# A change to a kernel

A Trainium2 kernel in raw Bass. Each change is traced through the code before it is run; then its result is given, and at the end why.

## The inputs

From the reference program:

~~~python
D_MODEL = 1024
BATCH = 1
SEQ = 1024
DEPTH = 1
HEAD_DIM = 64
CONV_WIDTH = D_MODEL // 2
CONV_K = 3
N_Q_HEADS = (D_MODEL // 2) // HEAD_DIM
N_KV_HEADS = 2
Q_PER_KV = N_Q_HEADS // N_KV_HEADS
ATTN_WIDTH = N_Q_HEADS * HEAD_DIM
KV_WIDTH = N_KV_HEADS * HEAD_DIM
MIX_WIDTH = CONV_WIDTH + ATTN_WIDTH
IN_WIDTH = 3 * CONV_WIDTH + ATTN_WIDTH + 2 * KV_WIDTH
WINDOW = 128
BLOCK = 128
N_BUCKETS = 32
MAX_DISTANCE = 128
N_EXPERTS = 32
TOP_K = 4
D_FF = D_MODEL
SWIGLU_LIMIT = 7.0
SWIGLU_ALPHA = 1.702
MOE_BLOCK = 128
EPS = 1e-5
kernel_name = "hymba_conv_swa_sink_t5_moe_block"
_drawn_inputs = setup_inputs
def setup_inputs(seed: int = 0) -> dict:
    key = jax.random.key(seed)
    ks = jax.random.split(key, 20)
    f32 = jnp.float32
    nrm = lambda k, shape, s: jax.random.normal(k, shape, f32) * s
    return {
        "x": nrm(ks[0], (BATCH, SEQ, D_MODEL), 1.0),
        "norm_mix": 1.0 + nrm(ks[1], (DEPTH, D_MODEL), 0.02),
        "w_in": nrm(ks[2], (DEPTH, D_MODEL, IN_WIDTH), D_MODEL ** -0.5),
        "b_in": nrm(ks[3], (DEPTH, IN_WIDTH), 0.02),
        "conv_w": nrm(ks[4], (DEPTH, CONV_K, CONV_WIDTH), CONV_K ** -0.5),
        "q_norm": 1.0 + nrm(ks[5], (DEPTH, HEAD_DIM), 0.02),
        "k_norm": 1.0 + nrm(ks[6], (DEPTH, HEAD_DIM), 0.02),
        "sinks": nrm(ks[7], (DEPTH, N_Q_HEADS), 1.0),
        "rel_bias": nrm(ks[8], (N_BUCKETS, N_Q_HEADS), 0.1),
        "out_norm_conv": 1.0 + nrm(ks[9], (DEPTH, CONV_WIDTH), 0.02),
        "out_norm_attn": 1.0 + nrm(ks[10], (DEPTH, ATTN_WIDTH), 0.02),
        "w_out": nrm(ks[11], (DEPTH, MIX_WIDTH, D_MODEL), MIX_WIDTH ** -0.5),
        "b_out": nrm(ks[12], (DEPTH, D_MODEL), 0.02),
        "norm_ffn": 1.0 + nrm(ks[13], (DEPTH, D_MODEL), 0.02),
        "w_router": nrm(ks[14], (DEPTH, D_MODEL, N_EXPERTS), D_MODEL ** -0.5),
        "b_router": nrm(ks[15], (DEPTH, N_EXPERTS), 0.01),
        "w1": nrm(ks[16], (DEPTH, N_EXPERTS, D_MODEL, 2 * D_FF), D_MODEL ** -0.5),
        "b1": nrm(ks[17], (DEPTH, N_EXPERTS, 2 * D_FF), 0.02),
        "w2": nrm(ks[18], (DEPTH, N_EXPERTS, D_FF, D_MODEL), D_FF ** -0.5),
        "b2": nrm(ks[19], (DEPTH, N_EXPERTS, D_MODEL), 0.02),
    }
def setup_inputs(seed=0):
    import zlib
    import numpy as np
    out = dict(_drawn_inputs(seed))
    spreads = {}
    factors = {'sinks': 5.325, 'b1': 6.852, 'b2': 7.921}
    for name, (base, spread) in spreads.items():
        noise = np.random.default_rng([zlib.crc32(name.encode()), seed]).standard_normal(out[name].shape)
        drawn = base * np.exp(spread * noise) if base else spread * noise
        out[name] = __import__('jax').numpy.asarray(drawn.astype(out[name].dtype))
    for name, factor in factors.items():
        out[name] = (out[name] * factor).astype(out[name].dtype)
    return out
~~~

## The kernel

This version passes the check below. Parts that the changes do not touch are left out, as marked.

~~~python
from contextlib import ExitStack
import numpy as np
import concourse.bass as bass
from concourse import mybir
ALU = mybir.AluOpType
ACT = mybir.ActivationFunctionType
F32 = mybir.dt.float32
BF16 = mybir.dt.bfloat16
I32 = mybir.dt.int32
U32 = mybir.dt.uint32
AX_X = mybir.AxisListType.X
P = 128
D = 1024
S = 1024
NB = S // P
KD = D // P
CW = 512
# ... lines 18 to 31 left out
ALPHA = 1.702
EPS = 1e-5
MASKED = -1e30
CAP = 256
SIZE_STEP = 8
SIZES = tuple(range(P, 209, SIZE_STEP)) + (CAP,)
PIECES = 12
P1 = 8
LOADS = PIECES // 2
PW = 256
# ... lines 42 to 47 stand in the diff
C_EXPERT = C_HOT - 1
C_MASK = C_HOT + REL_W
C_FLIP = C_MASK + REL_W
C_W = C_FLIP + P
def constants():
# ... lines 53 to 56 left out
    c[:, C_IOTA:C_IOTA + CAP] = np.arange(CAP)
# ... lines 58 to 74 left out
    def __init__(self, sem, unit=1, credit=0):
        self.sem, self.unit, self.credit = sem, unit, credit
# ... lines 77 to 81 left out
        self.sem, self.per, self.n = sem, per, 0
# ... lines 83 to 93 left out
def mixer(nc, x_rows, out_rows, h2_rows, rel_rows, norm_mix, w_in, b_in, conv_w, q_norm, k_norm, sinks,
          rel_bias, out_norm_conv, out_norm_attn, w_out, b_out, norm_ffn, w_router, b_router, const,
          cst, picked, gates, before):
    ident = cst[:, C_ID:C_ID + P]
    with ExitStack() as ctx:
        def sb(name, shape, dt=F32):
            return ctx.enter_context(nc.sbuf_tensor(name, shape, dt))
# ... lines 101 to 103 left out
        def sem(name):
            all_sems.append(ctx.enter_context(nc.semaphore(name)))
            return all_sems[-1]
        credited = []
        def event(name, unit=1, credit=0):
            e = Event(sem(name), unit, credit)
            if credit:
                credited.append(e)
            return e
# ... lines 113 to 160 left out
        small = sb("small", [P, 160])
# ... lines 162 to 208 left out
        x_turned = [event("x_turned_a"), event("x_turned_b")]
# ... lines 210 to 287 left out
        def wait(eng, e, t):
            eng.wait_ge(e.sem, e.of(t))
        @block.sync
        def _(sp):
# ... lines 292 to 301 left out
            def load_conv_w(c):
                for j in range(3):
                    first = j * CW + c * P
                    sp.dma_start(w_in_sb[:, :, first:first + P], w_rows[:, :, first:first + P]).then_inc(conv_w_loaded[c], 16)
# ... lines 306 to 314 left out
            def load_block(n, rows):
                wait(sp, x_normed, n)
                sp.dma_start(x_in[:], rows).then_inc(x_loaded.sem, 16)
# ... lines 318 to 325 left out
        def _(pool):
# ... lines 327 to 352 left out
            def one_block(t, more):
# ... lines 354 to 357 left out
                nc.gpsimd.tensor_tensor(bias_all[:, :, 0:P], bias_prev[:],
                                        cst[:, C_ONES:C_ONES + P].unsqueeze(1).broadcast_to([P, NH, P]),
                                        ALU.mult).then_inc(bias_switched.sem, 1)
# ... lines 361 to 364 left out
                nc.gpsimd.tensor_tensor(conv_s[:], conv_y[:], conv_g_col.unsqueeze(2).broadcast_to([P, CC, P]),
                                        ALU.mult).then_inc(conv_scaled.sem, 1)
# ... lines 367 to 379 left out
        def _(act):
            def prepare(n):
# ... lines 382 to 384 left out
                nc.scalar.activation(xn[:], x_in[:], ACT.Copy, scale=rstd_x).then_inc(x_normed.sem, 1)
# ... lines 386 to 398 left out
            nc.scalar.activation(q_scale_col[:], q_norm_col, ACT.Copy, scale=HD ** -0.5).then_inc(scale_made, 1)
# ... lines 400 to 402 left out
            def one_block(t, more):
# ... lines 404 to 410 left out
                nc.scalar.activation(qT[:].rearrange("p h q -> p (h q)"), ps_s[:, 0:512],
                                     ACT.Copy, scale=q_scale_col[:]).then_inc(qT_ready.sem, 1)
# ... lines 413 to 445 left out
        def _(dve):
# ... lines 447 to 451 left out
            def read_hT(n, i):
                wait(dve, x_turned[i], n)
                nc.vector.tensor_tensor(hT[:, 4 * i:4 * i + 4, :],
                                        ps_c[:, i, :].rearrange("p (k q) -> p k q", k=4),
                                        norm_mix_col[:, 4 * i:4 * i + 4].unsqueeze(2).broadcast_to([P, 4, P]),
                                        ALU.mult).then_inc(hT_ready[i].sem, 1)
# ... lines 458 to 482 left out
            def gate_input(t, c):
                wait(dve, conv_done[c], t)
                wait(dve, u_ready[c], t)
                nc.vector.scalar_tensor_tensor(out=conv_x[:, c, 2:], in0=ps_c[:, c % 2, P:2 * P],
                                               scalar=b_in_col[:, CC + c:CC + c + 1], in1=conv_u[:, c % 2, :],
                                               op0=ALU.add, op1=ALU.mult).then_inc(gated[c].sem, 1)
            def add_taps(t, c):
# ... lines 490 to 495 left out
                nc.vector.scalar_tensor_tensor(
                    out=conv_t[:, 2, :], in0=conv_x[:, c, 0:P], scalar=conv_w_col[:, 0, c:c + 1],
                    in1=conv_t[:, 1, :], op0=ALU.mult, op1=ALU.add).then_inc(tapped[c].sem, 1)
            def gate_output(t, c):
                wait(dve, tapped[c], t)
                nc.vector.scalar_tensor_tensor(out=conv_y[:, c, :], in0=ps_c[:, c % 2, 0:P], scalar=b_in_col[:, c:c + 1],
                                               in1=conv_t[:, 2, :], op0=ALU.add, op1=ALU.mult).then_inc(conv_out[c].sem, 1)
# ... lines 503 to 509 left out
            def find_top(t, i):
# ... lines 511 to 513 left out
                nc.vector.tensor_scalar(neg_top[:, part], top[:, part], -1.0, None,
                                        ALU.mult).then_inc(neg_ready[i].sem, 1)
# ... lines 516 to 537 left out
            def one_block(t, more):
# ... lines 539 to 574 left out
                nc.vector.tensor_tensor(attn[:].rearrange("p (h d) -> p h d", d=HD),
                                        ps_c[:, 0, :].rearrange("p (h d) -> p h d", d=HD),
                                        rdenom.unsqueeze(2).broadcast_to([P, NH, HD]), ALU.mult).then_inc(attn_ready.sem, 1)
# ... lines 578 to 581 left out
                nc.vector.tensor_tensor(attnT[:], ps_c[:, 1, :].rearrange("p (c q) -> p c q", c=CC),
                                        attn_g_col.unsqueeze(2).broadcast_to([P, CC, P]),
                                        ALU.mult).then_inc(attnT_ready.sem, 1)
# ... lines 585 to 597 left out
                nc.vector.scalar_tensor_tensor(out=x1[:], in0=ps_s[:, D:2 * D], scalar=rstd_ca[:, 1:2],
                                               in1=x1[:], op0=ALU.mult, op1=ALU.add).then_inc(x1_ready.sem, 1)
# ... lines 600 to 604 left out
                nc.vector.scalar_tensor_tensor(out=h2[:], in0=x1[:], scalar=rstd_f, in1=norm_ffn_row[:],
                                               op0=ALU.mult, op1=ALU.mult).then_inc(h2_ready.sem, 1)
# ... lines 607 to 614 left out
                nc.vector.tensor_scalar(neg_best, best[:, 0:1], -1.0, None, ALU.mult).then_inc(best_ready.sem, 1)
# ... lines 616 to 627 left out
                then_wait(t, nc.vector.tensor_scalar(gate4, exp4, rsum4, None, ALU.mult))
# ... lines 629 to 637 left out
        def _(pe):
            def turn_x(n, i):
                for k in range(4 * i, 4 * i + 4):
                    last = pe.transpose(ps_c[:, i, (k % 4) * P:(k % 4 + 1) * P], xn[:, k * P:(k + 1) * P], ident)
                last.then_inc(x_turned[i].sem, 1)
# ... lines 643 to 653 left out
            def project_conv(t, c, parts=range(3)):
                pe.wait_ge(conv_w_loaded[c], 48)
                for j in parts:
                    for k in range(KD):
                        first = j * CW + c * P
# ... lines 659 to 681 left out
            pe.transpose(ps_s[:, 512:554], vector_rows, ident[0:42, 0:42]).then_inc(vectors_turned, 1)
# ... lines 683 to 693 left out
            def one_block(t, more):
# ... lines 695 to 735 left out
                for n in range(2):
# ... lines 737 to 739 left out
                    if n == 0:
                        wait(pe, attn_ready, t)
                        wait(pe, conv_out[3], t)
                        for c in range(CC):
                            turned = pe.transpose(ps_c[:, 1, c * P:(c + 1) * P], attn[:, c * P:(c + 1) * P], ident)
                        turned.then_inc(attn_turned.sem, 1)
                last.then_inc(conv_mixed.sem, 1)
                if more:
                    wait(pe, x_normed, t + 1)
                    turn_x(t + 1, 0)
# ... lines 750 to 755 left out
                if more:
                    turn_x(t + 1, 1)
                    project_q(t + 1)
                wait(pe, h2_ready, t)
                for i in range(2):
                    for k in range(4 * i, 4 * i + 4):
                        last = pe.transpose(ps_s[:, k * P:(k + 1) * P], h2[:, k * P:(k + 1) * P], ident)
# ... lines 763 to 766 left out
                for k in range(KD):
                    if k % 4 == 0:
                        wait(pe, h2T_ready[k // 4], t)
                    last = pe.matmul(ps_route, h2T[:, k, :], w_router_sb[:, k, :], start=(k == 0), stop=(k == KD - 1))
                last.then_inc(routed.sem, 1)
            with pe.Fori(0, NB - 1) as t:
                one_block(t, True)
            one_block(NB - 1, False)
def experts(nc, h2_rows, out_rows, w1, b1, w2, b2, cst, picked, gates, before):
    ident = cst[:, C_ID:C_ID + P]
# ... lines 777 to 783 stand in the diff
        def ps(name, shape):
            return ctx.enter_context(nc.psum_tensor(name, shape, F32))
        def sem(name):
            return ctx.enter_context(nc.semaphore(name))
        credited = []
        def event(name, unit=1, credit=0):
            e = Event(sem(name), unit, credit)
            if credit:
                credited.append(e)
            return e
        def wait(eng, e, t):
            eng.wait_ge(e.sem, e.of(t))
        w_slot = sb("w_slot", [P, LOADS, KD, 2 * PW])
        b1T = sb("b1T", [P, 2 * P1, NE])
        b2T = sb("b2T", [P, KD, NE])
        b1_cur = sb("b1_cur", [P, 2 * P1])
        b2_cur = sb("b2_cur", [P, KD])
# ... lines 801 to 809 left out
        iota_b = sb("iota_b", [P, CAP], BF16)
        place_cur = sb("place_cur", [P, NB])
        token = sb("token", [P, NB])
        match = sb("match", [P, NB, CAP], BF16)
# ... lines 814 to 817 left out
        gate_cur = sb("gate_cur", [P, 2])
        idx_cur = sb("idx_cur", [P, 2], I32)
        x_got = sb("x_got", [P, 2, D])
        xT = sb("xT", [P, KD, CAP])
        glu = sb("glu", [P, 3, CAP])
# ... lines 823 to 829 stand in the diff
        carrier = sb("carrier", [P, 3])
        counts = sb("counts", [P, NE])
# ... lines 832 to 838 left out
        limits = sb("limits", [P, 2, last_size])
        fields = sb("fields", [P, 3])
        reached = sb("reached", [P, 2, len(SIZES)])
        order_key = sb("order_key", [P, 1])
        order_rank = sb("order_rank", [P, 1])
        earlier = sb("earlier", [P, P])
        order = sb("order", [P, P])
        ends = sb("ends", [1, len(SIZES)], I32)
        narrow = sb("narrow", [P, 8])
        ps_unit = [ps(f"ps_unit{i}", [P, 2, CAP]) for i in range(3)]
        ps_list = ps("ps_list", [P, 512])
# ... lines 850 to 858 stand in the diff
        buffers = sem("expert_buffers_cleared")
        counters_copied = sem("counters_copied")
# ... lines 861 to 875 left out
        list_read = event("list_read")
        idx_ready = event("idx_ready")
# ... lines 878 to 884 stand in the diff
        b1_ready = event("b1_ready")
        cur_ready = event("cur_ready")
        b2_ready = event("b2_ready")
        glu_ready = [event(f"glu_ready{p}") for p in range(P1)]
# ... lines 889 to 896 stand in the diff
        out_read = [event(f"out_read{m}", 1, 1) for m in range(2)]
        min_ready = [event(f"min_ready{c}") for c in range(W1_LOADS)]
# ... lines 899 to 906 stand in the diff
        TABLES = 5
        block = ctx.enter_context(nc.Block())
        def job_loop(eng):
            eng.wait_ge(table_ready, TABLES)
            n = eng.value_load(jobs[0:1, 0:1], min_val=1, max_val=most_jobs)
            return eng.Fori(0, n)
        def job_counts(eng):
            eng.wait_ge(table_ready, TABLES)
# ... lines 915 to 920 stand in the diff
            return job_row[0:1, bass.ds(q + P, 1)]
        def size_of(eng, q):
            return eng.value_load(size_at(q), min_val=0, max_val=last_size)
        @block.sync
        def _(sp):
            def load_pieces(i, e):
                w, first = (w1, 2 * i * PW) if 2 * i < P1 else (w2, (2 * i - P1) * PW)
                src = w[0, e, :, first:first + 2 * PW].rearrange("o (k p) f -> p (o k) f", p=P)
# ... lines 929 to 936 left out
        def _(pool):
            pool.dma_start(y_rows[0:NE, :, :].rearrange("e h f -> e (h f)"), b1[0]).then_inc(pool_moved.sem, 16)
# ... lines 939 to 942 left out
            nc.gpsimd.memset(x_got[:], 0.0).then_inc(buffers, 1)
            pool.wait_ge(carrier_cleared, 1)
            def second_block(size, move):
                (small, a), (middle, b), (_, c) = second_rows
                with pool.If(size > small):
                    with pool.If(size > middle):
# ... lines 949 to 957 left out
            def get(done, i, n):
                nc.gpsimd.indirect_dma_start(
                    out=x_got[0:n, i, :], out_offset=None, in_=h2_rows,
                    in_offset=bass.IndirectOffsetOnAxis(ap=idx_next[0:n, i:i + 1], axis=0)).then_inc(done.sem, 16)
            def gather(t):
                get(gathered_a, 0, P)
                second_block(size_of(pool, t), lambda n: get(gathered_b, 1, n))
            def scatter(t):
                def put(i, n):
                    nc.gpsimd.indirect_dma_start(
                        out=out_rows, out_offset=bass.IndirectOffsetOnAxis(ap=idx_cur[0:n, i:i + 1], axis=0),
                        in_=y_rows[0:n, i, :], in_offset=None, compute_op=ALU.add).then_inc(pool_moved.sem, 16)
# ... lines 970 to 973 left out
            get(gathered_a, 0, P)
            get(gathered_b, 1, P)
            wait(pool, gathered_a, 0)
            wait(pool, gathered_b, 0)
# ... lines 978 to 984 left out
            for g in range(PARTS):
                rows = slice(0, (PARTS - g) * NE)
                if g > 0:
                    nc.gpsimd.tensor_tensor(bias_rows[rows, :], bias_rows[rows, :], bias_parts[rows, :],
                                            ALU.subtract).then_inc(part_made, 1)
                    pool.wait_ge(part_made, 2 * g)
                nc.gpsimd.tensor_copy(bias_parts[rows, :], bias_rows[rows, :]).then_inc(part_made, 1)
                pool.wait_ge(part_made, 2 * g + 1)
# ... lines 993 to 1010 stand in the diff
                    wait(pool, rows_moved, t - 1)
                    wait(pool, out_read[1], t)
                    carry_wait(q, 1)
                    nc.gpsimd.indirect_dma_start(
                        out=out_rows, out_offset=bass.IndirectOffsetOnAxis(ap=idx_cur[:, 0:1], axis=0),
                        in_=y_rows[:, 0, :], in_offset=None, compute_op=ALU.add).then_inc(rows_moved.sem, 16)
            pool.wait_ge(gathered_a.sem, 16)
            wait(pool, pool_moved, wide - 1)
            wait(pool, rows_moved, narrow_jobs - 1)
        @block.scalar
        def _(act):
            nc.scalar.copy(iota_b[:], cst[:, C_IOTA:C_IOTA + CAP]).then_inc(counters_copied, 1)
            nc.scalar.copy(entry[:, :, 0], cst[:, C_TOK:C_TOK + NB]).then_inc(counters_copied, 1)
            nc.scalar.copy(entry[:, :, 1], cst[:, C_TOK + NB:C_TOK + 2 * NB]).then_inc(counters_copied, 1)
            for bank in (*(u[:].rearrange("p u n -> p (u n)") for u in ps_unit),
                         *(y[:].rearrange("p h u n -> p (h u n)") for y in ps_y)):
                nc.scalar.activation(bank, cst[:, 0:2 * CAP], ACT.Copy, scale=0.0).then_inc(units_cleared, 1)
            act.wait_ge(biases_read, 3)
            def wide_job(q):
                e = expert_of(act, q)
                wait(act, unit_read[PIECES - 1], q - 1)
                nc.scalar.copy(b2_cur[:], b2T[:, :, bass.ds(e, 1)].rearrange("p m o -> p (m o)")).then_inc(b2_ready.sem, 1)
                for p in range(P1):
                    wait(act, glu_ready[p], q)
                    nc.scalar.activation(sig[:, p % 3, :], glu[:, p % 3, :], ACT.Sigmoid,
                                         scale=ALPHA).then_inc(sig_ready[p].sem, 1)
                wait(act, b2_ready, q)
                for p in range(P1, PIECES):
                    wait(act, unit_done[p], q)
                    for u in range(2):
                        m = 2 * (p - P1) + u
# ... lines 1042 to 1047 stand in the diff
                    nc.scalar.activation(sig[:, c % 2, :], glu[:, c % 2, :], ACT.Sigmoid,
                                         scale=ALPHA).then_inc(sigmoid_ready[c].sem, 1)
                wait(act, cur_ready, q)
                for m in range(2):
                    wait(act, w_used[W1_LOADS + m], q)
                    nc.scalar.activation(y_rows[:, 0, m * LW:(m + 1) * LW], ps_out[m], ACT.Identity,
                                         scale=gate_cur[:, 0:1]).then_inc(out_read[m].sem, 1)
            wide, narrow_jobs = job_counts(act)
            with act.If(wide > 0):
                with act.Fori(0, wide) as q:
                    wide_job(q)
            with act.If(narrow_jobs > 0):
                with act.Fori(0, narrow_jobs) as t:
                    narrow_job(t, t + wide)
        @block.vector
        def _(dve):
# ... lines 1064 to 1075 left out
            def read_list(t):
# ... lines 1077 to 1080 left out
                v.scalar_tensor_tensor(out=idx_next[:], in0=list_sb[:, :, 0], scalar=32.0, in1=list_sb[:, :, 1],
                                       op0=ALU.mult, op1=ALU.add).then_inc(idx_ready.sem, 1)
# ... lines 1083 to 1096 left out
            then_wait(v.tensor_tensor(rank[:], rank[:], picked[:], ALU.mult))
            then_wait(v.tensor_tensor(place[:], rank[:], other[:], ALU.add))
            dve.wait_ge(counters_copied, 3)
            then_wait(v.tensor_scalar(over[:, 0, :], counts[:], float(CAP), 1.0, ALU.is_gt, ALU.add))
            for i in range(2, S // CAP):
                then_wait(v.tensor_scalar(over[:, 1, :], counts[:], float(CAP * i), None, ALU.is_gt))
                then_wait(v.tensor_tensor(over[:, 0, :], over[:, 0, :], over[:, 1, :], ALU.add))
            then_wait(v.tensor_tensor_scan(last_job[:], cst[:, C_ONES:C_ONES + NE], over[:, 0, :], 0.0, ALU.mult, ALU.add))
            job = cst[:, C_PART:C_PART + 1]
            then_wait(v.tensor_scalar(ended[:], last_job[:], job, None, ALU.is_le))
            then_wait(v.tensor_tensor(pick_e[:, 0, :], ended[:], over[:, 0, :], ALU.mult))
# ... lines 1108 to 1111 left out
            then_wait(v.tensor_scalar(fields[:, 2:3], narrow[:, 2:3], float(CAP), None, ALU.mult))
            then_wait(v.tensor_scalar(pick_e[:, 1, :], cst[:, C_E:C_E + NE], fields[:, 0:1], None, ALU.is_equal))
            then_wait(v.tensor_tensor(pick_e[:, 0, :], pick_e[:, 1, :], counts[:], ALU.mult))
            then_wait(v.tensor_reduce(narrow[:, 3:4], pick_e[:, 0, :], AX_X, ALU.add))
            then_wait(v.tensor_tensor(narrow[:, 4:5], narrow[:, 3:4], fields[:, 2:3], ALU.subtract))
            assert SIZES[:-1] == tuple(SIZES[0] + SIZE_STEP * i for i in range(last_size))
            then_wait(v.tensor_scalar(limits[:, 0, :], cst[:, C_IOTA:C_IOTA + last_size], float(SIZE_STEP), float(SIZES[0]),
                                      ALU.mult, ALU.add))
            then_wait(v.tensor_scalar(limits[:, 1, :], limits[:, 0, :], narrow[:, 4:5], None, ALU.is_lt))
            then_wait(v.tensor_reduce(fields[:, 1:2], limits[:, 1, :], AX_X, ALU.add))
            v.tensor_scalar(narrow[:, 5:6], narrow[:, 0:1], NE - 0.5, 4096.0, ALU.is_gt, ALU.mult)
            then_wait(v.scalar_tensor_tensor(out=narrow[:, 6:7], in0=fields[:, 1:2], scalar=-float(P), in1=job,
                                             op0=ALU.mult, op1=ALU.add))
            then_wait(v.tensor_tensor(order_key[:], narrow[:, 5:6], narrow[:, 6:7], ALU.add))
            then_wait(v.tensor_scalar(reached[:, 0, :], cst[:, C_IOTA:C_IOTA + len(SIZES)], float(P),
                                      float(P * (1 - last_size)), ALU.mult, ALU.add))
# ... lines 1128 to 1131 left out
            v.tensor_copy(ends[:], ps_list[0:1, 3 * P:3 * P + len(SIZES)]).then_inc(table_ready, 1)
            v.tensor_tensor(jobs[0:1, 1:2], last_job[0:1, NE - 1:NE],
                            ps_list[0:1, 3 * P + last_size - 1:3 * P + last_size], ALU.subtract).then_inc(table_ready, 1)
# ... lines 1135 to 1138 left out
            v.tensor_copy(base_row[:], ps_list[:, 3 * P:4 * P]).then_inc(table_ready, 1)
            dve.wait_ge(table_ready, TABLES)
# ... lines 1141 to 1147 stand in the diff
                                ALU.add, ALU.min).then_inc(glu_ready[p].sem, 1)
                v.tensor_scalar(lin[:, p % 3, :], ps_unit[p % 3][:, 1, :], b1_cur[:, 2 * p + 1:2 * p + 2], LIMIT + 1.0,
                                ALU.add, ALU.min).then_inc(unit_read[p].sem, 1)
            def finish(q, p):
                wait(dve, sig_ready[p], q)
                v.tensor_tensor(sig[:, p % 3, :], sig[:, p % 3, :], glu[:, p % 3, :], ALU.mult).then_inc(scaled[p].sem, 1)
# ... lines 1154 to 1166 stand in the diff
            v.tensor_copy(b1_units[:, :, 0, :], turned[:, :, 0, :]).then_inc(biases_read, 1)
            v.tensor_scalar(b1_units[:, :, 1, :], turned[:, :, 1, :], 1.0, None, ALU.add).then_inc(biases_read, 1)
            v.tensor_copy(b2T[:], ps_x[1][:].rearrange("p a b -> p (a b)")[:, 0:KD * NE].rearrange(
                "p (m e) -> p m e", e=NE)).then_inc(biases_read, 1)
            read_list(0)
            then_wait(v.tensor_copy(expert_row[:], ps_list[:, P:2 * P]))
# ... lines 1173 to 1179 stand in the diff
                wait(dve, b1_ready, q)
                for p in range(P1):
                    if p >= 1:
                        finish(q, p - 1)
                    clip(q, p)
                    if p == 0:
                        match_tokens(q + 1, bass.ds(e_next, 1), base_row[:, bass.ds(q + 1, 1)])
                    if p == 3:
                        wait(dve, gate_summed, q)
                        wait(dve, pool_moved, q - 1)
                        v.tensor_copy(idx_cur[:], idx_next[:])
                        v.tensor_copy(gate_cur[:], gate_next[:]).then_inc(cur_ready.sem, 1)
# ... lines 1192 to 1202 stand in the diff
                v.tensor_copy(entry[:, :, 2:5], gate_parts[:, :, :, e].rearrange("p b g o -> p b (g o)"))
                wait(dve, place_taken, t)
# ... lines 1205 to 1207 left out
            def read_narrow_list(t):
# ... lines 1209 to 1211 left out
                v.scalar_tensor_tensor(out=idx_next[:, 0:1], in0=list_sb[:, 0, 0:1], scalar=32.0, in1=list_sb[:, 0, 1:2],
                                       op0=ALU.mult, op1=ALU.add).then_inc(idx_ready.sem, 1)
                v.tensor_reduce(gate_next[:, 0:1], list_sb[:, 0, 2:5], AX_X, ALU.add).then_inc(gate_summed.sem, 1)
            def clip_rows(t, q, c):
# ... lines 1216 to 1218 left out
                v.tensor_scalar(lin[:, c % 2, :], pairs[:, :, 1], LIMIT, -LIMIT, ALU.min,
                                ALU.max).then_inc(hid_read[c].sem, 1)
            def finish_rows(t, c):
                wait(dve, sigmoid_ready[c], t)
# ... lines 1223 to 1237 stand in the diff
                v.tensor_scalar(chosen[:], cst[0:PARTS * NE, C_EXPERT:C_EXPERT + 1].broadcast_to([PARTS * NE, P]),
# ... lines 1239 to 1246 stand in the diff
                    if c == 1:
                        wait(dve, gate_summed, q)
                        wait(dve, pool_moved, wide - 1)
                        wait(dve, rows_moved, t - 1)
# ... lines 1251 to 1264 stand in the diff
        @block.tensor
        def _(pe):
# ... lines 1267 to 1273 left out
            def turn_x(t, i):
                if i == 0:
# ... lines 1276 to 1303 stand in the diff
                            w, moving = w_slot[:, p // 2, k, first + u:first + PW:2], xT
                        else:
                            w, moving = w_slot[:, p // 2, k, first + u * P:first + (u + 1) * P], act_T
                        last = pe.matmul(ps_unit[p % 3][:, u, 0:n], w, moving[:, k, 0:n],
                                         start=(k == 0), stop=(k == KD - 1))
                last.then_inc(unit_done[p].sem, 1)
            def run_job(q, n):
                for p in range(PIECES):
# ... lines 1312 to 1351 stand in the diff
                pe.matmul(ps_hid[c % 2], chosen[:], bias_parts[:, c * LW:(c + 1) * LW],
                          start=False, stop=True).then_inc(w_used[c].sem, 1)
            def second_layer(t, q, m, ks):
                for k in ks:
# ... lines 1356 to 1387 stand in the diff
                        run_job(q, SIZES[v])
            pe.matmul(ps_list[:, 0:NB * NE], cst[:, C_TRI:C_TRI + P], picked[:].rearrange("p b e -> p (b e)"),
# ... lines 1390 to 1394 left out
            for m in range(2 * P1):
                first = (m // 2) * PW + m % 2
                pe.transpose(ps_x[0][:].rearrange("p a b -> p (a b)")[:, m * NE:(m + 1) * NE],
                             y_rows[0:NE, :, :].rearrange("e h f -> e (h f)")[:, first:first + PW - 1:2], ident[0:NE, 0:NE])
            for m in range(KD):
                last = pe.transpose(ps_x[1][:].rearrange("p a b -> p (a b)")[:, m * NE:(m + 1) * NE],
                                    b2_rows[0:NE, m * P:(m + 1) * P], ident[0:NE, 0:NE])
            last.then_inc(biases_turned, 1)
            pe.wait_ge(fields_ready, 1)
            pe.matmul(ps_list[:, 2 * P:3 * P], order_key[:].broadcast_to([P, P]), ident, start=True, stop=True)
            pe.matmul(ps_list[:, 3 * P:3 * P + len(SIZES)], ones, reached[:, 1, :], start=True,
# ... lines 1406 to 1414 left out
            for i in range(4):
                turn_x(0, i)
            pe.wait_ge(table_ready, TABLES)
            wide, narrow_jobs = job_counts(pe)
            at = [0] + [pe.value_load(ends[0:1, i:i + 1], min_val=0, max_val=most_jobs) for i in range(last_size)]
            for i in range(last_size):
                run_size(last_size - i, at[i], at[i + 1])
            pe.wait_ge(part_made, 2 * PARTS - 1)
            with pe.If(narrow_jobs > 0):
                with pe.Fori(0, narrow_jobs) as t:
                    narrow_job(t, t + wide)
def program(nc, x, norm_mix, w_in, b_in, conv_w, q_norm, k_norm, sinks, rel_bias, out_norm_conv,
# ... lines 1427 to 1431 left out
    with ExitStack() as ctx:
        cst = ctx.enter_context(nc.sbuf_tensor("cst", [P, C_HOT], F32))
        picked = ctx.enter_context(nc.sbuf_tensor("picked", [P, NB, NE], F32))
        gates = ctx.enter_context(nc.sbuf_tensor("gates", [P, NB, NE], F32))
        before = ctx.enter_context(nc.sbuf_tensor("before", [P, NB + 1, NE], F32))
# ... lines 1437 to 1460 left out
~~~

## The check

Each version is built for the chip and then run in the instruction-level simulator with its race detector on. The run must end, and the outputs must be finite and agree with the reference within bounds. A version can fail by a data race, a semaphore race, a deadlock, NaN or inf, wrong values, a read of memory that it has not written, or a refusal by the build. The simulator fills memory that was never written with NaN and refuses most reads of bytes that still belong to an earlier tile.

## Change 1, to the kernel above

~~~diff
--- before.py
+++ after.py
@@ -42,6 +42,7 @@
 LW = 2 * PW
 W1_LOADS = P1 // 2
 PARTS = 3
+Q = 32
 BIAS_W = 3 * D
 REL_W = 384
 C_ID, C_TRI, C_IOTA, C_ONES, C_E, C_PART, C_TOK, C_HOT = 0, 128, 256, 512, 640, 672, 673, 690
@@ -777,7 +778,8 @@
     ones = cst[:, C_ONES:C_ONES + P]
     last_size = len(SIZES) - 1
     most_jobs = NE + S * TOP_K // CAP
-    second_rows = ((SIZES.index(144), 16), (SIZES.index(192), 64), (last_size, P))
+    small = SIZES.index(144)
+    second_rows = ((small, 16), (SIZES.index(192), 64), (last_size, P))
     with ExitStack() as ctx:
         def sb(name, shape, dt=F32):
             return ctx.enter_context(nc.sbuf_tensor(name, shape, dt))
@@ -823,7 +825,7 @@
         lin = sb("lin", [P, 3, CAP])
         sig = sb("sig", [P, 3, CAP])
         act_T = sb("act_T", [P, P1, CAP])
-        act_rows = sb("act_rows", [P, 2, PW])
+        act_rows = sb("act_rows", [P, 2 * PW])
         yT = sb("yT", [P, KD, CAP])
         b2_rows = yT[:].rearrange("p m n -> p (m n)")[:, 0:D]
         y_rows = sb("y_rows", [P, 2, D])
@@ -850,9 +852,7 @@
         ps_x = [ps(f"ps_x{i}", [P, 2, CAP]) for i in range(2)]
         ps_y = [ps(f"ps_y{i}", [P, 2, 2, P]) for i in range(2)]
         ps_hid = [ps_unit[i][:].rearrange("p u n -> p (u n)") for i in range(2)]
-        ps_act = ps_unit[2][:].rearrange("p c (u n) -> p c u n", u=2)
         ps_out = [y[:].rearrange("p h u n -> p (h u n)") for y in ps_y]
-        ps_rows = [x[:].rearrange("p c (h n) -> p (c h) n", h=2) for x in ps_x]
         biases_turned = sem("biases_turned")
         biases_read = sem("biases_read")
         carrier_cleared = sem("carrier_cleared")
@@ -878,7 +878,8 @@
         gathered_a = event("gathered_a", 16)
         gathered_b = event("gathered_b", 16)
         x_turned = [event(f"x_rows_turned{i}") for i in range(4)]
-        xT_ready = [event(f"xT_ready{i}") for i in range(4)]
+        xT_read = sem("first_rows_read")
+        xT_ready = event("xT_ready")
         w_loaded = [event(f"w_loaded{i}", 16) for i in range(LOADS)]
         unit_done = [event(f"unit_done{p}", 1, 1) for p in range(PIECES)]
         unit_read = [event(f"unit_read{p}", 1, 1) for p in range(PIECES)]
@@ -889,8 +890,8 @@
         sig_ready = [event(f"sig_ready{p}") for p in range(P1)]
         scaled = [event(f"scaled{p}") for p in range(P1)]
         act_ready = [event(f"act_ready{p}") for p in range(P1)]
-        y_turned = [event(f"y_turned{i}") for i in range(4)]
-        y_read = [event(f"y_read{i}", 1, 1) for i in range(4)]
+        y_turned = event("y_turned")
+        y_gated = event("y_gated")
         w_used = [unit_done[2 * i + 1] for i in range(LOADS)]
         chosen_ready = event("chosen_ready")
         hid_read = [event(f"hid_read{c}", 1, 1) for c in range(W1_LOADS)]
@@ -899,8 +900,7 @@
         sigmoid_ready = [event(f"sigmoid_ready{c}") for c in range(W1_LOADS)]
         gated_ready = [event(f"gated_ready{c}") for c in range(W1_LOADS)]
         rows_ready = [event(f"rows_ready{c}") for c in range(W1_LOADS)]
-        act_turned = [event(f"act_turned{c}") for c in range(W1_LOADS)]
-        actT_ready = [event(f"actT_ready{c}") for c in range(W1_LOADS)]
+        actT_ready = [event(f"actT_ready{i}") for i in range(2)]
         pool_moved = Event(sem("pool_moved"), 32, 1)
         rows_moved = Event(sem("rows_moved"), 16, 1)
         carried = [event(f"carried{i}", 1, 1) for i in range(2)]
@@ -915,6 +915,11 @@
             wide = eng.value_load(ends[0:1, last_size - 1:last_size], min_val=0, max_val=most_jobs)
             narrow_jobs = eng.value_load(jobs[0:1, 1:2], min_val=0, max_val=most_jobs)
             return wide, narrow_jobs
+        def turn_squares(out, rows, tokens):
+            for c in range(P // Q):
+                last = nc.vector.transpose(out[c * Q:(c + 1) * Q, :, tokens],
+                                           rows.rearrange("p (k c j) -> p k c j", c=P // Q, j=Q)[:, :, c, :])
+            return last
         def expert_of(eng, q):
             return eng.value_load(job_row[0:1, bass.ds(q, 1)], min_val=0, max_val=NE - 1)
         def size_at(q):
@@ -993,18 +998,18 @@
             wide, narrow_jobs = job_counts(pool)
             with pool.If(wide > 0):
                 with pool.Fori(0, wide) as q:
-                    wait(pool, x_turned[3], q)
+                    wait(pool, xT_ready, q)
                     wait(pool, idx_ready, q + 1)
                     carry_wait(q, 0)
                     gather(q + 1)
                     wait(pool, pool_moved, q - 1)
-                    wait(pool, y_read[3], q)
+                    wait(pool, y_gated, q)
                     carry_wait(q, 1)
                     scatter(q)
             with pool.If(narrow_jobs > 0):
                 with pool.Fori(0, narrow_jobs) as t:
                     q = t + wide
-                    wait(pool, x_turned[3], q)
+                    wait(pool, xT_ready, q)
                     wait(pool, idx_ready, q + 1)
                     carry_wait(q, 0)
                     get(gathered_a, 0, P)
@@ -1042,6 +1047,10 @@
                         last = nc.scalar.activation(yT[:, m, :], ps_unit[p % 3][:, u, :], ACT.Identity,
                                                     bias=b2_cur[:, m:m + 1])
                     last.then_inc(unit_read[p].sem, 1)
+                wait(act, y_turned, q)
+                for h in range(2):
+                    last = nc.scalar.activation(y_rows[:, h, :], y_rows[:, h, :], ACT.Copy, scale=gate_cur[:, h:h + 1])
+                last.then_inc(y_gated.sem, 1)
             def narrow_job(t, q):
                 for c in range(W1_LOADS):
                     wait(act, min_ready[c], t)
@@ -1141,7 +1150,7 @@
             match_tokens(0, bass.ds(expert_of(dve, 0), 1), base_row[:, 0:1])
             def read_xT(t, i):
                 wait(dve, x_turned[i], t)
-                v.tensor_copy(xT[:, 2 * i:2 * i + 2, :], ps_x[i % 2][:]).then_inc(xT_ready[i].sem, 1)
+                v.tensor_copy(xT[:, 2 * i:2 * i + 2, :], ps_x[i % 2][:]).then_inc(xT_read if i < 3 else xT_ready.sem, 1)
             def clip(q, p):
                 wait(dve, unit_done[p], q)
                 v.tensor_scalar(glu[:, p % 3, :], ps_unit[p % 3][:, 0, :], b1_cur[:, 2 * p:2 * p + 1], LIMIT,
@@ -1154,13 +1163,17 @@
                 wait(dve, scaled[p], q)
                 v.scalar_tensor_tensor(out=act_T[:, p, :], in0=lin[:, p % 3, :], scalar=1.0 - LIMIT, in1=sig[:, p % 3, :],
                                        op0=ALU.max, op1=ALU.mult).then_inc(act_ready[p].sem, 1)
-            def read_y(q, i):
-                wait(dve, y_turned[i], q)
-                for h in range(2):
-                    last = v.tensor_scalar(y_rows[:, h, i * PW:(i + 1) * PW],
-                                           ps_y[i % 2][:, h, :, :].rearrange("p u c -> p (u c)"),
-                                           gate_cur[:, h:h + 1], None, ALU.mult)
-                last.then_inc(y_read[i].sem, 1)
+            def turn_x(t, squares):
+                for a in range(squares):
+                    last = turn_squares(xT, x_got[a % 4 * Q:(a % 4 + 1) * Q, a // 4, :], slice(a * Q, (a + 1) * Q))
+                last.then_inc(xT_ready.sem, 1)
+            def turn_y(q, squares):
+                wait(dve, unit_read[PIECES - 1], q)
+                for a in range(squares):
+                    rows = y_rows[a % 4 * Q:(a % 4 + 1) * Q, a // 4, :].rearrange("p (m c j) -> p m c j", c=P // Q, j=Q)
+                    for c in range(P // Q):
+                        last = v.transpose(rows[:, :, c, :], yT[c * Q:(c + 1) * Q, :, a * Q:(a + 1) * Q])
+                last.then_inc(y_turned.sem, 1)
             dve.wait_ge(biases_turned, 1)
             turned = ps_x[0][:].rearrange("p a b -> p (a b)").rearrange("p (j u e) -> p j u e", u=2, e=NE)
             b1_units = b1T[:].rearrange("p (j u) e -> p j u e", u=2)
@@ -1173,7 +1186,7 @@
             for i in range(4):
                 read_xT(0, i)
             dve.wait_ge(biases_read, 3)
-            def wide_job(q):
+            def wide_job(q, squares):
                 e = expert_of(dve, q)
                 e_next = expert_of(dve, q + 1)
                 v.tensor_copy(b1_cur[:], b1T[:, :, bass.ds(e, 1)].rearrange("p m o -> p (m o)")).then_inc(b1_ready.sem, 1)
@@ -1192,11 +1205,10 @@
                         wait(dve, cur_ready, q)
                         read_list(q + 1)
                 finish(q, P1 - 1)
-                for i in range(4):
-                    if i >= 1:
-                        read_y(q, i - 1)
-                    read_xT(q + 1, i)
-                read_y(q, 3)
+                wait(dve, gathered_a, q + 1)
+                wait(dve, gathered_b, q + 1)
+                turn_x(q + 1, squares)
+                turn_y(q, squares)
             def match_narrow(t, e, base):
                 v.tensor_scalar(place_cur[:], place[:, :, e].rearrange("p b o -> p (b o)"),
                                 base, None, ALU.subtract).then_inc(place_taken.sem, 1)
@@ -1223,15 +1235,15 @@
                 v.tensor_tensor(sig[:, c % 2, :], sig[:, c % 2, :], glu[:, c % 2, :],
                                 ALU.mult).then_inc(gated_ready[c].sem, 1)
                 wait(dve, gated_ready[c], t)
-                v.scalar_tensor_tensor(out=act_rows[:, c % 2, :], in0=lin[:, c % 2, :], scalar=1.0, in1=sig[:, c % 2, :],
-                                       op0=ALU.add, op1=ALU.mult).then_inc(rows_ready[c].sem, 1)
-            def read_actT(t, c):
-                wait(dve, act_turned[c], t)
-                v.tensor_copy(act_T[:, 2 * c:2 * c + 2, 0:P], ps_act[:, c % 2, :, :]).then_inc(actT_ready[c].sem, 1)
-            def read_rows(t, i):
-                wait(dve, x_turned[i], t)
-                first = 4 * (i // 2)
-                v.tensor_copy(xT[:, first:first + 4, 0:P], ps_rows[i // 2]).then_inc(xT_ready[i].sem, 1)
+                v.scalar_tensor_tensor(out=act_rows[:, c % 2 * PW:(c % 2 + 1) * PW], in0=lin[:, c % 2, :], scalar=1.0,
+                                       in1=sig[:, c % 2, :], op0=ALU.add, op1=ALU.mult).then_inc(rows_ready[c].sem, 1)
+            def turn_act(t, i):
+                wait(dve, rows_ready[2 * i], t)
+                wait(dve, rows_ready[2 * i + 1], t)
+                for a in range(P // Q):
+                    last = turn_squares(act_T[:, 4 * i:4 * i + 4, :], act_rows[a * Q:(a + 1) * Q, :],
+                                        slice(a * Q, (a + 1) * Q))
+                last.then_inc(actT_ready[i].sem, 1)
             def narrow_job(t, q):
                 e_next = expert_of(dve, q + 1)
                 wait(dve, w_used[LOADS - 1], q - 1)
@@ -1239,8 +1251,6 @@
                                 expert_row[0:PARTS * NE, bass.ds(q, 1)], None, ALU.is_equal).then_inc(chosen_ready.sem, 1)
                 for c in range(W1_LOADS):
                     clip_rows(t, q, c)
-                    if c >= 1:
-                        read_actT(t, c - 1)
                     if c == 0:
                         match_narrow(q + 1, bass.ds(e_next, 1), base_row[:, bass.ds(q + 1, 1)])
                     finish_rows(t, c)
@@ -1251,14 +1261,19 @@
                         v.tensor_copy(idx_cur[:, 0:1], idx_next[:, 0:1])
                         v.tensor_copy(gate_cur[:, 0:1], gate_next[:, 0:1]).then_inc(cur_ready.sem, 1)
                         wait(dve, cur_ready, q)
+                        turn_act(t, 0)
                         read_narrow_list(q + 1)
-                read_actT(t, W1_LOADS - 1)
-                read_rows(q + 1, 1)
-                read_rows(q + 1, 3)
+                turn_act(t, 1)
+                wait(dve, gathered_a, q + 1)
+                turn_x(q + 1, P // Q)
             wide, narrow_jobs = job_counts(dve)
-            with dve.If(wide > 0):
-                with dve.Fori(0, wide) as q:
-                    wide_job(q)
+            most_wide = dve.value_load(ends[0:1, last_size - 1 - small:last_size - small], min_val=0, max_val=most_jobs)
+            with dve.If(most_wide > 0):
+                with dve.Fori(0, most_wide) as q:
+                    wide_job(q, CAP // Q)
+            with dve.If(most_wide < wide):
+                with dve.Fori(most_wide, wide) as q:
+                    wide_job(q, P // Q + 1)
             with dve.If(narrow_jobs > 0):
                 with dve.Fori(0, narrow_jobs) as t:
                     narrow_job(t, t + wide)
@@ -1276,28 +1291,21 @@
                     wait(pe, gathered_a, t)
                     wait(pe, gathered_b, t)
                 if i >= 2:
-                    wait(pe, xT_ready[i - 2], t)
+                    pe.wait_ge(xT_read, i - 1)
                 for c in range(2):
                     for h in range(2):
                         k = 2 * i + c
                         last = pe.transpose(ps_x[i % 2][:, c, h * P:(h + 1) * P], x_got[:, h, k * P:(k + 1) * P], ident)
                 last.then_inc(x_turned[i].sem, 1)
-            def turn_y(q, i, n):
-                wait(pe, unit_read[P1 + i], q)
-                wait(pe, y_read[(i + 2) % 4], q - 1 if i < 2 else q)
-                for u in range(2):
-                    for h in range(1 if n <= P else 2):
-                        last = pe.transpose(ps_y[i % 2][:, h, u, :], yT[:, 2 * i + u, h * P:(h + 1) * P], ident)
-                last.then_inc(y_turned[i].sem, 1)
             def piece(q, p, n):
+                if p == 0:
+                    wait(pe, xT_ready, q)
                 if p % 2 == 0:
                     wait(pe, w_loaded[p // 2], q)
                 first = p % 2 * PW
                 wait(pe, unit_read[(p + 9) % PIECES], q - 1 if p < 3 else q)
                 for u in range(2):
                     for k in range(KD):
-                        if p == 0 and u == 0 and k % 2 == 0:
-                            wait(pe, xT_ready[k // 2], q)
                         if p == P1 and u == 0 and k in (0, 6, 7):
                             wait(pe, act_ready[max(k, 5)], q)
                         if p < P1:
@@ -1312,40 +1320,17 @@
                     piece(q, p, n)
                     if p == 2:
                         list_tokens(q + 1)
-                    if p == P1 - 1:
-                        turn_x(q + 1, 0)
-                        turn_x(q + 1, 1)
-                    if p > P1:
-                        if p == PIECES - 1:
-                            turn_x(q + 1, 2)
-                        turn_y(q, p - P1 - 1, n)
-                turn_x(q + 1, 3)
-                turn_y(q, 3, n)
             def list_rows(t):
                 wait(pe, matched, t)
                 for b in range(NB):
                     last = pe.matmul(ps_list[:, 0:5], match[:, b, 0:P], entry[:, b, :], start=(b == 0), stop=(b == NB - 1))
                 last.then_inc(listed.sem, 1)
-            def turn_rows(t, i):
-                if i == 1:
-                    wait(pe, gathered_a, t)
-                for c in range(4):
-                    k = 4 * (i // 2) + c
-                    last = pe.transpose(ps_rows[i // 2][:, c, :], x_got[:, 0, k * P:(k + 1) * P], ident)
-                last.then_inc(x_turned[i].sem, 1)
-            def turn_act(t, c):
-                wait(pe, rows_ready[c], t)
-                if c >= 2:
-                    wait(pe, actT_ready[c - 2], t)
-                for u in range(2):
-                    last = pe.transpose(ps_act[:, c % 2, u, :], act_rows[:, c % 2, u * P:(u + 1) * P], ident)
-                last.then_inc(act_turned[c].sem, 1)
             def first_layer(t, q, c):
+                if c == 0:
+                    wait(pe, xT_ready, q)
                 wait(pe, w_loaded[c], q)
                 wait(pe, hid_read[(c + 2) % W1_LOADS], t - 1 if c < 2 else t)
                 for k in range(KD):
-                    if c == 0 and k % 4 == 0:
-                        wait(pe, xT_ready[2 * (k // 4) + 1], q)
                     pe.matmul(ps_hid[c % 2], xT[:, k, 0:P], w_slot[:, c, k, :], start=(k == 0), stop=False)
                 if c == 0:
                     wait(pe, chosen_ready, t)
@@ -1356,32 +1341,26 @@
                     if k == 0:
                         wait(pe, w_loaded[W1_LOADS + m], q)
                         wait(pe, out_read[m], t - 1)
-                    if m == 0 and k % 2 == 0:
-                        wait(pe, actT_ready[k // 2], t)
+                    if m == 0 and k % 4 == 0:
+                        wait(pe, actT_ready[k // 4], t)
                     pe.matmul(ps_out[m], act_T[:, k, 0:P], w_slot[:, W1_LOADS + m, k, :], start=(k == 0), stop=False)
             def add_out_bias(q, m):
                 first = 2 * D + m * LW
                 pe.matmul(ps_out[m], chosen[:], bias_parts[:, first:first + LW],
                           start=False, stop=True).then_inc(w_used[W1_LOADS + m].sem, 1)
             def narrow_job(t, q):
-                wait(pe, y_read[2], wide - 1)
-                wait(pe, y_read[3], wide - 1)
+                wait(pe, unit_read[PIECES - 3], wide - 1)
+                wait(pe, unit_read[PIECES - 2], wide - 1)
                 first_layer(t, q, 0)
                 first_layer(t, q, 1)
                 list_rows(q + 1)
-                turn_act(t, 0)
                 first_layer(t, q, 2)
-                turn_act(t, 1)
                 first_layer(t, q, 3)
-                turn_act(t, 2)
-                second_layer(t, q, 0, range(0, 6))
-                turn_act(t, 3)
-                turn_rows(q + 1, 1)
-                turn_rows(q + 1, 3)
-                second_layer(t, q, 1, range(0, 6))
-                for m in range(2):
-                    second_layer(t, q, m, range(6, KD))
-                    add_out_bias(q, m)
+                for ks in (range(0, 4), range(4, KD)):
+                    for m in range(2):
+                        second_layer(t, q, m, ks)
+                        if ks[-1] == KD - 1:
+                            add_out_bias(q, m)
             def run_size(v, lo, hi):
                 with pe.If(lo < hi):
                     with pe.Fori(lo, hi) as q:
~~~

### Trace

1. Hunks in order.
   - `Q = 32`; `small = SIZES.index(144)`, reused in `second_rows`.
   - `act_rows` becomes [P, 512]. `ps_act` and `ps_rows` go.
   - `xT_ready` becomes one event, with `xT_read` for the first job. `y_turned` and `y_gated` become single events, `y_read` and `act_turned` go, and `actT_ready` has 2 entries.
   - `turn_squares` is a VectorE transpose in 32-wide squares.
   - Pool waits `xT_ready` instead of `x_turned[3]`, and `y_gated` instead of `y_read[3]`.
   - ScalarE scales `y_rows` in place by `gate_cur`.
   - VectorE gains `turn_x`, `turn_y` and `turn_act`, and splits the wide loop at `most_wide`.
   - TensorE loses those transposes and takes `xT_ready` waits, plus `unit_read[PIECES - 3]` and `[PIECES - 2]` in the narrow job.

2. Shapes of the squares. In `turn_x`, `x_got[a % 4 * Q:..., a // 4, :]` is [32, 1024], viewed as k=8, c=4, j=32. The input `[:, :, c, :]` is [32, 8, 32] and the output `xT[c*32:(c+1)*32, :, a*32:...]` is [32, 8, 32]. Element d = 128k + 32c + j goes to partition 32c+j, slot k, column 32a + row. For a=5 the source is block 1, partitions 32..63, which is token 160, and the column is 160. Both agree. `turn_y` inverts this mapping. `turn_act` views 512 columns as k=4 and fills `act_T[:, 4i:4i+4, :]`; chunk c sits at columns 256*(c%2), so chunk 0 gives slots 0,1 and chunk 1 slots 2,3. Correct.

3. Is the operand legal? Source and destination are SBUF and F32. The Trainium skill's VectorE page gives the transpose as 32x32 blocks into SBUF; eight blocks in a row are eight independent transposes. That page does not state a dtype limit for it, so the three-dimensional F32 form keeps a small builder risk. There is one SBUF input, so the two-quadrant hang condition does not apply.

4. Which jobs get 5 squares? SIZES is 128, 136, 144, ..., 208, 256: 12 entries, `last_size` 11, `small` 2. `run_size(last_size - i, at[i], at[i + 1])` makes `ends[i]` the count of jobs with size index at least 11-i. `ends[8]` therefore counts index >= 3, sizes 152 and up. Jobs from `most_wide` to `wide` have size 136 or 144, and 5*32 = 160 covers them. The second block's scatter there moves 16 rows, inside the 32 turned. Sizes descend. Job `q+1` is turned with job q's count: the first 5-square job gets 8, later ones get 5, the first narrow job gets at least 5. Job 0 comes from `read_xT`, all 256 columns. Enough in every case.

5. Is `y_rows` all written before ScalarE's `y_rows[:, h, :]` reads 128 partitions of both blocks? A 5-square job writes only partitions 0..31 of block 1. When an 8-square job runs first, partitions 32..127 hold finite old values, rescaled and never scattered. When `most_wide` is 0 while `wide` is above 0, partitions 32..127 of block 1 have no printed earlier write, since the b1 DMA covers only `y_rows[0:NE, ...]`. That would read unwritten bytes. It depends on the counts: 1024*4/32 = 128 tokens per expert on average, spread at least about 10.6, so more than 144 is 1.5 deviations, with 32 experts. Some expert above 144 is very likely, and size 256 jobs come first. A residual risk, not a certain fault.

6. Events on `xT`. The three `xT_read` increments come from VectorE in order; TensorE waits 1 for i=2 (read 0 freed `ps_x[0]`) and 2 for i=3. `xT_ready` gets one increment from `read_xT(0, 3)`, and one per job from `turn_x`, so the wait for q is q+1. First, middle and last trips agree. The overwrite of `xT` for q+1 comes after `clip(q, 7)`, which waits `unit_done[7]`, the last reader of `xT`. In narrow jobs `turn_x` follows the clip of c=3; that wait is among omitted lines, but the clip consumes the sum that the `w_used[3]` matmul ends.

7. Removed TensorE gather waits. VectorE now waits `gathered_a` and `gathered_b` at q+1 before `turn_x`, and only `gathered_a` in narrow jobs, where 4 squares read block 0 alone. Pool overwrites `x_got` only after `xT_ready` of q, incremented by the last VectorE reader in its FIFO. For q=0 the TensorE reads precede it through `x_turned[3]`. `idx_next` is rewritten in job q+1, after VectorE has seen the gathers of q+1. Ordered.

8. `yT` and `y_rows`. `turn_y` waits `unit_read[PIECES - 1]`, the final ScalarE write of `yT`; ScalarE is strict FIFO. ScalarE rewrites `yT` in q+1 only after its own `y_turned` wait in q. It scales, then increments `y_gated`; Pool waits it and scatters. VectorE's next `turn_y` comes after `wait(dve, pool_moved, q - 1)` in its job, which for q+1 is scatter q. `gate_cur` is replaced after the same wait, and was complete at `wait(dve, cur_ready, q)` before ScalarE read it.

9. Could the wide jobs lock up? Pool job 0: `xT_ready` 1 is present, `idx_ready` comes from `read_list(1)` at p=3, gather 1 is issued, then `y_gated` is waited. VectorE's end of job waits for that gather, not the scatter, then turns x and y. TensorE's pieces 8..11 need `act_ready` and ScalarE's reads, neither needing the squares. TensorE's piece 0 of job 1 waits `xT_ready` 2, given before `turn_y`. No circle.

10. Narrow PSUM use. `ps_hid` 0 and 1 are `ps_unit[0]` and `[1]`; the last wide pieces there are 9 and 10, exactly the two waited events. With `wide` = 0 the wait of -1 is met by credit 1. Piece 11 uses `ps_unit[2]`, another bank. `ps_out` is no longer touched by wide jobs; ScalarE's initial clear of it precedes its sigmoids, on which `rows_ready` and `actT_ready` rest.

11. Narrow act path. `finish_rows(t, 1)` precedes `turn_act(t, 0)`, which waits `rows_ready[0]` and `[1]`. Chunks 2,3 overwrite `act_rows` after those reads: `finish_rows` first waits `gated_ready[c]`, whose increment is on a VectorE instruction issued behind the transposes of `turn_act(t, 0)`. `act_T` from the previous job is free by `wait(dve, w_used[LOADS - 1], q - 1)`: `add_out_bias` for m=1 is TensorE's last. While `turn_act(t, 1)` writes slots 4..7, TensorE may read slots 0..3, which are disjoint. `second_layer` waits `actT_ready[0]` at k=0 and `[1]` at k=4, on m=0, issued before m=1.

12. Remaining legality. `Fori(most_wide, wide)` under `If(most_wide < wide)` has the form of `run_size`. In-place ScalarE Copy with a [P, 1] scale reads and writes the same elements. `second_block` rebinds `small` locally. Semaphores drop, and the PSUM tensors stay the same.

13. Weighing: no fault follows on the expected counts. The riskiest new access is ScalarE's whole-`y_rows` read in step 5, closed when at least one job exceeds 144 rows, because that job runs `wide_job(q, CAP // Q)` first. Next is the transpose's accepted form in step 3. The forecast is a pass.

Verdict before the run: it passes the check (chance of passing: 80 in 100).

### Result

The version passed the check. It also gave the right result on a Trainium2 chip.

## Why change 1 passed

A near version failed with a data race:

~~~text
PsumBankConflict: PSUM bank conflict (core 0): PE WRITE(ps_unit0) and the earlier Activation READ(ps_unit0) both use PSUM bank 0, partitions 0-31, and nothing orders them: the earlier instruction is Activation instruction #504 and engine PE is only synchronized with Activation instructions through #502.
Prior Instruction I-1692 : ACT Activation out=[dt.float32@yT_set+768:[[2048, 128], [1, 256]]] in=[dt.float32@ps_unit0_set+256:[[512, 128], [1, 256]], dt.float32@b2_cur_set+3:[[8, 128], [1, 1]], 1, 0] func=ActivationFunctionType.Identity  update:S[unit_read9]++1
[cut]
~~~

From that version to this one:

~~~diff
--- before.py
+++ after.py
@@ -1350,4 +1350,6 @@
                           start=False, stop=True).then_inc(w_used[W1_LOADS + m].sem, 1)
             def narrow_job(t, q):
+                wait(pe, unit_read[PIECES - 3], wide - 1)
+                wait(pe, unit_read[PIECES - 2], wide - 1)
                 first_layer(t, q, 0)
                 first_layer(t, q, 1)
~~~

The easiest place to break is the hand-over from wide jobs to narrow jobs on the first-layer banks. `ps_hid` is a view of `ps_unit[0]` and `ps_unit[1]`. In a wide job ScalarE reads these last for pieces 9 and 10, into `yT`. The change deletes TensorE's `turn_y` with its `wait(pe, unit_read[P1 + i], q)`, and the `y_read` waits that opened the narrow job. The new `wait(pe, xT_ready, q)` is no substitute, since VectorE runs `turn_x(q + 1, squares)` before the `turn_y` that waits `unit_read[PIECES - 1]`.

The lines that keep it right are `wait(pe, unit_read[PIECES - 3], wide - 1)` and the same with `PIECES - 2`: events 9 and 10. The near version lacks only these two. Its message names a PE write to `ps_unit0` against Activation instruction #504, which updates `unit_read9` and writes `yT` at offset 768, the second half of piece 9. PE was synchronised only through #502, likely piece 8's read, which piece 11 waits for. The printed part of the message does not name the piece 10 pair; a version without that wait alone is not run. Between wide jobs `unit_read[(p + 9) % PIECES]` already covers this. The rule comes from the message and the Trainium skill's PSUM page: two engines on one bank and quadrant must be ordered.

The trace in hindsight. The forecast was right. Step 10 decided it: "exactly the two waited events" recounts to pieces 9 and 10 on `ps_unit[0]` and `ps_unit[1]`, the first of them the pair in the near version's message. It did not say that the `xT_ready` wait leaves these banks open, and step 13 ranked `y_rows` as riskier.



The result settles step 3's doubt about the transpose's form and, for the inputs run, step 5's doubt about unwritten `y_rows`; the job sizes of that run are not shown. Step 5 rested on an estimate of the counts. Steps 7 and 9 leaned on left-out lines for `carry_wait` and for how `gathered_b` advances when the second block is small.

To carry over. When a change moves work off an engine, list the waits that leave with it, and for each PSUM bank that a later phase reuses under another name, find the wait that still orders the earlier phase's last reader before the first new write.
